# A change to a kernel

A Trainium2 kernel in Tile. Each change is traced through the code before it is run; then its result is given, and at the end why.

## The inputs

From the reference program:

~~~python
D_MODEL = 1024
BATCH = 1
SEQ = 256
DEPTH = 2
GRID_W = 64
CTX_LEN = 256
MIX = 256
N_BRANCH = 4
RET_HEADS = 4
RET_HEAD_DIM = MIX // RET_HEADS
CHUNK = 128
POOL_WINDOWS = (2, 4, 8, 16)
POOL_GROUP = MIX // len(POOL_WINDOWS)
FFT_GROUPS = 4
FFT_GROUP_DIM = MIX // FFT_GROUPS
D_FF = -(-8 * D_MODEL // (3 * 256)) * 256
IN_WIDTH = 9 * MIX + N_BRANCH * D_MODEL
ROPE_BASE = 10000.0
EPS = 1e-6
kernel_name = 'hybrid_retention_conv_fourier_pool_dit_block'
_drawn_inputs = setup_inputs
def setup_inputs(seed: int = 0) -> dict:
    key = jax.random.key(seed)
    ks = jax.random.split(key, 16)
    nrm = lambda k, shape, s: jax.random.normal(k, shape, jnp.float32) * s
    base_decay = jnp.asarray(np.log(2.0 ** (5 + np.arange(RET_HEADS)) - 1.0).astype(np.float32))
    return {
        'x': nrm(ks[0], (BATCH, SEQ, D_MODEL), 1.0),
        'c': nrm(ks[1], (BATCH, D_MODEL), 1.0),
        'ctx': nrm(ks[2], (BATCH, CTX_LEN, D_MODEL), 1.0),
        'c_ctx': nrm(ks[3], (D_MODEL,), 1.0),
        'w_mod': nrm(ks[4], (DEPTH, D_MODEL, 6 * D_MODEL), 0.5 * D_MODEL ** -0.5),
        'b_mod': nrm(ks[5], (DEPTH, 6 * D_MODEL), 0.02),
        'norm_g': 1.0 + nrm(ks[6], (DEPTH, 4, D_MODEL), 0.02),
        'w_in': nrm(ks[7], (DEPTH, D_MODEL, IN_WIDTH), D_MODEL ** -0.5),
        'ret_decay': base_decay[None, None, :] + nrm(ks[8], (DEPTH, 2, RET_HEADS), 0.1),
        'conv_w': nrm(ks[9], (DEPTH, 3, MIX), 3 ** -0.5),
        'pool_w': nrm(ks[10], (DEPTH, len(POOL_WINDOWS), POOL_GROUP, POOL_GROUP), POOL_GROUP ** -0.5),
        'pool_scale': 1.0 + nrm(ks[11], (DEPTH, MIX), 0.02),
        'w_branch': nrm(ks[12], (DEPTH, N_BRANCH, MIX, D_MODEL), MIX ** -0.5),
        'w_o': nrm(ks[13], (DEPTH, D_MODEL, D_MODEL), D_MODEL ** -0.5),
        'ffn_w_up': nrm(ks[14], (DEPTH, D_MODEL, 2 * D_FF), D_MODEL ** -0.5),
        'ffn_w_down': nrm(ks[15], (DEPTH, D_FF, D_MODEL), D_FF ** -0.5),
    }
def setup_inputs(seed=0):
    import zlib
    import numpy as np
    out = dict(_drawn_inputs(seed))
    spreads = {}
    factors = {}
    for name, (base, spread) in spreads.items():
        noise = np.random.default_rng([zlib.crc32(name.encode()), seed]).standard_normal(out[name].shape)
        drawn = base * np.exp(spread * noise) if base else spread * noise
        out[name] = __import__('jax').numpy.asarray(drawn.astype(out[name].dtype))
    for name, factor in factors.items():
        out[name] = (out[name] * factor).astype(out[name].dtype)
    return out
~~~

## The kernel

This version passes the check below. Parts that the changes do not touch are left out, as marked.

~~~python
from contextlib import ExitStack
import concourse.bass as bass
import concourse.tile as tile
from concourse import mybir
from concourse._compat import with_exitstack
F32 = mybir.dt.float32
F32R = mybir.dt.float32r
BF16 = mybir.dt.bfloat16
AF = mybir.ActivationFunctionType
ALU = mybir.AluOpType
AX = mybir.AxisListType
PSUM = bass.MemoryType.PSUM
DRAM = bass.MemoryType.DRAM
P = 128
D = 1024
KC = D // P
SEQ = 256
MIX = 256
HEADS = 4
DH = 64
NBR = 4
DFF = 2816
NF = DFF // P
DEPTH = 2
EPS = 1e-6
LOG2E = 1.4426950408889634
VROW = 528
PIECE = 33
MOD_ORDER = (0, 2, 1, 3, 6, 8, 7, 9, 4, 5, 10, 11)
Q, K, V, G, BG, CG, XV, FU, PU, GATE = 0, 2, 4, 6, 8, 10, 12, 14, 16, 18
KEEP = (2, 4, 3)
SPLIT = 8
class Block:
    def __init__(self, src, name, n=1024, split=True, pool=None):
        self.src, self.name, self.n, self.split, self.pool = src, name, n, split, pool
        self.raw = self.hi = self.lo = None
        self.done = False
class Step:
    def __init__(self, blocks, fn, free=None, tick=True):
        self.blocks, self.fn, self.tick = blocks, fn, tick
        self.free = blocks if free is None else free
class Weights:
    RAW, RING, AHEAD = 3, 4, 2
    def __init__(self, nc, raw, ring, blocks):
        self.nc, self.rawp, self.ring = nc, raw, ring
        self.blocks = blocks
        self.rung = [b for b in blocks if b.split and b.pool is None]
        n = 0
        for i, b in enumerate(blocks):
            b.at, b.nth = i, n
            n += b.split
        for i, b in enumerate(self.rung):
            b.turn = i
        self.loaded = self.cut = 0
    def _load(self):
        b = self.blocks[self.loaded]
        old = self.blocks[self.loaded - self.RAW] if self.loaded >= self.RAW else None
        if old is not None and not (old.hi is not None if old.split else old.done):
            return False
        b.raw = self.rawp.tile([P, 1280], F32, tag="raw", name=f"raw_{b.name}")[:, : b.n]
        self.nc.sync.dma_start(b.raw, b.src)
        self.loaded += 1
        return True
    def _split(self):
        b = self.blocks[self.cut]
        if b.split:
# ... lines 67 to 74 left out
            b.hi = pool.tile([P, n], F32R, tag=tag[0], name=f"hi_{b.name}")[:, : b.n]
            b.lo = pool.tile([P, n], F32R, tag=tag[1], name=f"lo_{b.name}")[:, : b.n]
# ... lines 77 to 80 left out
    def _due(self, upto):
        return self.blocks[self.cut].nth <= self.blocks[upto].nth + self.AHEAD
    def pump(self, upto):
        more = True
        while more:
            more = False
            while self.loaded < len(self.blocks) and self._load():
                more = True
            while self.cut < self.loaded and self._due(upto) and self._split():
                more = True
        assert self.cut > upto, (self.cut, upto)
@with_exitstack
def kernel_body(ctx: ExitStack, tc: tile.TileContext, a: dict, out: bass.AP):
    ctx.enter_context(tc.manual_schedule())
    nc = tc.nc
    def pool(name, bufs=1, stack=ctx, **kw):
        return stack.enter_context(tc.tile_pool(name=name, bufs=bufs, reuse_waits="tile", **kw))
    cst = pool("cst")
    dram = pool("scr", space=DRAM)
    sm = pool("sm", 4)
    md = pool("md")
# ... lines 102 to 108 left out
    def bank(tag, name, shape=None):
        t = banks[tag].tile([P, 512], F32, tag=tag, name=name)
        return t if shape is None else cut(t, shape)
    def cut(t, shape):
        n = 1
        for x in shape:
            n *= x
        t = t[:, :n]
        if len(shape) == 2:
            t = t.rearrange("p (a b) -> p a b", b=shape[1])
        if len(shape) == 3:
            t = t.rearrange("p (a b c) -> p a b c", b=shape[1], c=shape[2])
        return t
    def load(pl, shape, src, name, eng=None, **kw):
        t = pl.tile(shape, F32, name=name, **kw)
        (eng or nc.sync).dma_start(t, src)
        return t
    def split(hi, lo, src):
        nc.scalar.activation(hi, src, AF.Copy)
        nc.vector.tensor_tensor(lo, src, hi.bitcast(F32), op=ALU.subtract)
    def mm3(ps, st, mv, first, last):
        nc.tensor.matmul(ps, lhsT=st[0], rhs=mv[0], start=first, stop=False)
        nc.tensor.matmul(ps, lhsT=st[0], rhs=mv[1], start=False, stop=False)
        nc.tensor.matmul(ps, lhsT=st[1], rhs=mv[0], start=False, stop=last)
    sides = []
    def tick():
        for g in list(sides):
            if next(g, "end") == "end":
                sides.remove(g)
    cin = load(cst, [P, 2, KC], a["c_in"], "cin")
    start = ExitStack()
    x0 = pool("x0", stack=start)
    ident = load(cst, [P, P], a["c_ident"], "ident", nc.scalar)
    bcol = load(cst, [P, DEPTH, 4, KC], a["b_col"], "bcol", nc.scalar)
    gcol = load(cst, [P, DEPTH, 2, KC], a["g_col"], "gcol", nc.scalar)
# ... lines 144 to 148 left out
    mhalf = cst.tile([P, 4], F32, name="mhalf")
    nc.vector.memset(mhalf, -0.5)
    two = cst.tile([P, 2 * PIECE], F32, name="two")
    nc.vector.memset(two, 2.0)
    cs = cst.tile([P, KC, 32], F32, name="cs")
    nc.vector.memset(cs, 0.0)
    csig = cst.tile([P, 2, KC], F32, name="csig")
# ... lines 156 to 158 left out
    gscr = dram.tile([DEPTH, P, 512], F32, name="gscr")
    def mod_mm(l, g, k, half, raw):
        if (l, g) not in mods:
            mods[l, g] = bank("m", f"modps{l}{g}")
        ps = mods[l, g]
        for j in range(2):
            q = 2 * half + j
            nc.tensor.matmul(
                ps[32 * q : 32 * q + 32, :],
                lhsT=cs[:, k, :],
                rhs=raw[:, j * 512 : (j + 1) * 512],
                start=(k == 0),
                stop=(k == KC - 1),
            )
    def mod_tiles(l, g):
        return [cst.tile([P, 2, KC], F32, name=f"{n}{l}{g}") for n in ("am", "sh")]
    def mod_cols(l, g, half, tiles, rows):
        pt = bank("b", f"modt{l}{g}{half}", [4, 64])
        hs = slice(64 * half, 64 * half + 64)
        for cb in range(4):
            nc.tensor.transpose(pt[:, cb, :], rows[hs, cb * P : (cb + 1) * P], ident[hs, hs])
        am, sh = tiles
        ks = slice(4 * half, 4 * half + 4)
        for s in range(2):
            b = [bcol[:, l, 2 * g + kind, ks] for kind in range(2)]
            nc.vector.tensor_tensor(sh[:, s, ks], pt[:, :, s], b[0], op=ALU.add)
            nc.vector.tensor_tensor(am[:, s, ks], pt[:, :, 32 + s], b[1], op=ALU.add)
            nc.vector.scalar_tensor_tensor(
                am[:, s, ks], am[:, s, ks], 1.0, gcol[:, l, g, ks], op0=ALU.add, op1=ALU.mult
            )
    def mod_end(l, g):
        if g < 2:
            rows = md.tile([P, 512], F32, tag="rows", name="modrows")
# ... lines 192 to 197 left out
        else:
# ... lines 199 to 203 left out
            yield
    def mod_steps(l, g):
        res = []
        for k in range(KC):
            bl = [Block(a["w_mod"][l, g, k, h], f"mod{l}{g}{k}{h}", split=False) for h in range(2)]
            def fn(k=k, bl=bl):
                for h in range(2):
                    mod_mm(l, g, k, h, bl[h].raw)
                if k == KC - 1:
                    sides.append(mod_end(l, g))
            res.append(Step(bl, fn, tick=False))
        return res
    def gate_row(pl, l, which, s):
        t = pl.tile([P, 2, 512], F32, tag="grow", name=f"grow{l}{which}{s}", bufs=1)
        row = gscr[l, 64 * which + s : 64 * which + s + 1, :]
        nc.sync.dma_start(t, bass.AP(row.tensor, row.offset, [[0, P], [32 * 512, 2], [1, 512]]))
        return t.rearrange("p a b -> p (a b)")
    vscr = [dram.tile([DEPTH * HEADS, VROW], F32, name=f"vscr{i}") for i in range(2)]
    kdec = cst.tile([P, DEPTH, 2, 2, HEADS], F32, name="kdec")
    def decays():
        n = 18
        t = lambda name: cst.tile([P, n], F32, name=name)
        neg, mag, e, den, s, s2, pol, lg = (t(x) for x in ("dneg", "dmag", "de", "dden", "ds", "ds2", "dpol", "dlg"))
        nc.vector.tensor_scalar(neg, rd, -1.0, None, op0=ALU.mult)
        nc.vector.tensor_tensor(mag, neg, rd, op=ALU.min)
        nc.vector.tensor_scalar(mag, mag, LOG2E, None, op0=ALU.mult)
        nc.gpsimd.tensor_tensor(e, two[:, :n], mag, op=ALU.pow)
        yield
        nc.vector.tensor_scalar(den, e, 2.0, None, op0=ALU.add)
        nc.vector.reciprocal(den, den)
        nc.vector.tensor_tensor(s, e, den, op=ALU.mult)
        nc.vector.tensor_tensor(s2, s, s, op=ALU.mult)
        nc.vector.tensor_scalar(pol, s2, 1.0 / 19.0, None, op0=ALU.mult)
        for c in (17, 15, 13, 11, 9, 7, 5, 3):
            nc.vector.scalar_tensor_tensor(pol, pol, 1.0 / c, s2, op0=ALU.add, op1=ALU.mult)
        nc.vector.scalar_tensor_tensor(pol, pol, 1.0, s, op0=ALU.add, op1=ALU.mult)
        nc.vector.tensor_scalar(neg, rd, 0.0, None, op0=ALU.min)
        nc.vector.scalar_tensor_tensor(lg, pol, -2.0, neg, op0=ALU.mult, op1=ALU.add)
        nc.vector.tensor_scalar(lg, lg, LOG2E, None, op0=ALU.mult)
        y = cst.tile([P, 2 * PIECE], F32, name="dy")
        nc.vector.tensor_scalar(y, e12[:, 0, :], lg[:, 0:1], None, op0=ALU.mult)
        nc.vector.scalar_tensor_tensor(y, e12[:, 1, :], lg[:, 1:2], y, op0=ALU.mult, op1=ALU.add)
        ky = cst.tile([P, DEPTH, 2, 2, HEADS], F32, name="dky")
        for l in range(DEPTH):
            for jt in range(2):
                for d in range(2):
                    c0 = 2 + (l * 2 + d) * HEADS
                    nc.vector.tensor_scalar(
                        ky[:, l, jt, d, :], lg[:, c0 : c0 + HEADS], kexp[:, jt, d : d + 1], None, op0=ALU.mult
                    )
        v = cst.tile([P, 2 * PIECE], F32, name="dv")
        kf = ky.rearrange("p a b c d -> p (a b c d)")
        nc.gpsimd.tensor_tensor(kdec.rearrange("p a b c d -> p (a b c d)"), two[:, :32], kf, op=ALU.pow)
        nc.gpsimd.tensor_tensor(v, two, y, op=ALU.pow)
        yield
        for i in range(2):
            nc.sync.dma_start(
                vscr[i].rearrange("a (b c) -> (a b) c", c=PIECE), v[:, i * PIECE : (i + 1) * PIECE]
            )
    def square(src, acc):
        junk = sm.tile([P, 512], BF16, tag="junk", name="junk", bufs=1)
        nc.scalar.activation(junk, src, AF.Square, scale=1.0 / 32.0, accum_out=acc)
    def rstd2(ss):
        ms = sm.tile([P, 1], F32, tag="ms", name="ms")
        nc.vector.tensor_scalar(ms, ss[:, 0:1], ss[:, 1:2], EPS, op0=ALU.add, op1=ALU.add)
        r = sm.tile([P, 1], F32, tag="rs", name="rs")
        nc.gpsimd.tensor_tensor(r, ms, mhalf[:, 0:1], op=ALU.pow)
        return r
    def pair(name):
        return sm.tile([P, 2], F32, tag="ss", name=name, bufs=6)
    halves = [slice(0, 512), slice(512, 1024)]
    def modulate(src, s, k, am, sh, h, on_act):
        sl = slice(s * SEQ, (s + 1) * SEQ)
        f = sm.tile([P, SEQ], F32, tag="hf", name="hf", bufs=3)
        sc, b = am[:, s, k : k + 1], sh[:, s, k : k + 1]
        if on_act:
            nc.scalar.activation(f, src, AF.Identity, scale=sc, bias=b)
        else:
            nc.vector.tensor_scalar(f, src, sc, b, op0=ALU.mult, op1=ALU.add)
        split(h[0][k][:, sl], h[1][k][:, sl], f)
    def new_h(T, name):
        return [
            [hp.tile([P, T], F32R, tag=f"h{x}{k}", name=f"{name}{x}{k}") for k in range(KC)]
            for x in ("hi", "lo")
        ]
    xs = {}
    right = {}
    def chain(l, which, s, acc, ptag, h):
        gp = right["g"]
        grow = gate_row(gp, l, which, s)
        ts = (2 * s, 2 * s + 1)
        last = l == DEPTH - 1 and which == 1
        big = lambda name: gp.tile([P, 1024], F32, tag="big", name=name)
# ... lines 297 to 304 left out
        xn = {}
        for t in ts:
# ... lines 307 to 318 left out
            r = rstd2(ss)
            xn[t] = prod[t]
            nc.vector.tensor_scalar(xn[t], xs[t], r[:, 0:1], None, op0=ALU.mult)
            yield
        if last:
            return
        am, sh = mods[l, 1] if which == 0 else mods[l + 1, 0]
        for k in range(KC):
            pt = bank(ptag, f"xt{l}{which}{s}{k}")[:, :SEQ]
            for i, t in enumerate(ts):
                nc.tensor.transpose(pt[:, i * P : (i + 1) * P], xn[t][:, k * P : (k + 1) * P], ident)
            modulate(pt, s, k, am, sh, h, k % 2 == 1)
            if k % 2 == 1:
                yield
    def drain(g):
        for _ in g:
            pass
    def mixer(l, h, hnext):
        T = 512 if l == 0 else 256
        NS = T // SEQ
        NT = T // P
        ptag = ["b"]
        outer, early, late = ExitStack(), ExitStack(), ExitStack()
        P_ = {}
        steps = []
        def rt(tag, shape, name, bufs=1):
            n = 1
            for x in shape:
                n *= x
            return cut(P_["t"].tile([P, n], F32, tag=tag, name=name, bufs=bufs), shape)
        def ot(shape, name):
            return cut(P_["o"].tile([P, T + 32], F32, tag="o", name=name), shape)
        br, fix = [], {}
        vt = []
        def begin():
            bp = pool(f"br{l}", stack=outer)
            P_["m"] = pool(f"mg{l}", 2, stack=outer)
            P_["t"] = pool(f"rt{l}", stack=early)
            P_["o"] = pool(f"op{l}", 5, stack=early)
            for i in range(NBR):
                br.append([[bp.tile([P, T], F32R, name=f"br{l}{i}{c}{x}") for c in range(2)] for x in range(2)])
            t = P_["t"]
            fix["rope"] = load(t, [P, 2, SEQ], a["c_rope"], f"rope{l}")
            fix["inv"] = load(t, [P, 2, SEQ], a["c_inv"], f"inv{l}")
            fix["fcs"] = load(t, [P, 2 * P], a["c_fd"], f"fcs{l}")
            fix["fcn"] = load(t, [P, 2, 2, SEQ], a["c_fn"], f"fcn{l}")
            pw = t.tile([P, 2, P], F32, name=f"pw{l}")
            nc.vector.memset(pw, 0.0)
            for c in range(2):
                for j in range(2):
                    b = slice(j * DH, (j + 1) * DH)
                    nc.sync.dma_start(pw[b, c, b], a["pool_w"][l, 2 * c + j])
            fix["pw"] = pw
            vt.extend(rt(f"v{s}", [2, HEADS, DH], f"v{l}{s}") for s in range(2))
            fix["kt"] = rt("kt", [2, MIX], f"kt{l}")
        def proj(blk, name, ks=range(KC), ps=None, cols=slice(0, T)):
            if ps is None:
                ps = bank(ptag[0], name)[:, :T]
            for k in ks:
                sl = slice(k * P, (k + 1) * P)
                mm3(
                    ps[:, cols],
                    (blk.hi[:, sl], blk.lo[:, sl]),
                    (h[0][k][:, cols], h[1][k][:, cols]),
                    k == 0,
                    k == KC - 1,
                )
            return ps
        def center(ps, t):
            v3 = ps.rearrange("p (h d) -> p h d", d=DH)
            vm = sm.tile([P, HEADS], F32, tag="vm", name=f"vm{l}{t}")
            nc.vector.tensor_reduce(vm, v3, axis=AX.X, op=ALU.add)
            nc.vector.scalar_tensor_tensor(
                vt[t // 2][:, t % 2],
                vm.unsqueeze(2).to_broadcast([P, HEADS, DH]),
                -1.0 / DH,
                v3,
                op0=ALU.mult,
                op1=ALU.add,
            )
        def kv_ctx(blks):
            ps = [bank("b", f"kvps{t}") for t in range(2)]
            for k in range(KC):
                sl = slice((k % 2) * 512, (k % 2 + 1) * 512)
                w = blks[k // 2]
                for t in range(2):
                    ts = slice(SEQ + t * P, SEQ + (t + 1) * P)
                    mm3(ps[t], (h[0][k][:, ts], h[1][k][:, ts]), (w.hi[:, sl], w.lo[:, sl]), k == 0, k == KC - 1)
            for t in range(2):
                nc.scalar.activation(fix["kt"][:, t, :], ps[t][:, :MIX], AF.Copy)
                center(ps[t][:, MIX:], 2 + t)
        def v_step(blks):
            ps = [bank("b", f"vps{l}{i}", [2, MIX]) for i in range(NT // 2)]
            for t in range(NT):
                ts = slice(t * P, (t + 1) * P)
                for k in range(KC):
                    sl = slice((k % 4) * MIX, (k % 4 + 1) * MIX)
                    w = blks[k // 4]
                    mm3(
                        ps[t // 2][:, t % 2, :],
                        (h[0][k][:, ts], h[1][k][:, ts]),
                        (w.hi[:, sl], w.lo[:, sl]),
                        k == 0,
                        k == KC - 1,
                    )
                center(ps[t // 2][:, t % 2, :], t)
# ... lines 425 to 438 left out
        def g_step(blk, c):
            ps = proj(blk, f"gps{l}{c}")
            gs = rt("g", [T], f"g{l}{c}", 2)
            nc.scalar.activation(gs, ps, AF.Sigmoid)
            nc.vector.tensor_tensor(gs, gs, ps, op=ALU.mult)
            qk["g", c] = gs
            sides.append(retention(c))
        def vrow(i, hh, at, dims):
            row = vscr[i][l * HEADS + hh : l * HEADS + hh + 1, 0:1]
            return bass.AP(row.tensor, row.offset + at, dims)
        def retention(c):
            kT, qT, gs, kt = qk["k", c], qk["q", c], qk["g", c], fix["kt"]
            off = [slice(j * DH, (j + 1) * DH) for j in range(2)]
            qd = rt("qd", [2, SEQ], f"qd{l}{c}")
            dm = [rt(f"dm{j}", [2, SEQ], f"dm{l}{c}{j}") for j in range(2)]
            for j in range(2):
# ... lines 455 to 485 left out
            nc.vector.tensor_tensor(qd, qd, qT[:, :SEQ].unsqueeze(1).to_broadcast([P, 2, SEQ]), op=ALU.mult)
            def scores(s):
                sl = slice(s * SEQ, (s + 1) * SEQ)
                am = []
                for j in range(2):
                    pss = bank("a", f"sc{l}{c}{s}{j}", [2, SEQ])
                    for jt in range(2):
                        lo = s * SEQ + jt * P
                        nc.tensor.matmul(
                            pss[:, jt, :], lhsT=kT[off[j], lo : lo + P], rhs=qT[off[j], sl], start=True, stop=True
                        )
                    m = rt("am", [2, SEQ], "am", 3)
                    nc.vector.tensor_tensor(m, pss, dm[j][:, :, ::-1], op=ALU.mult)
                    am.append(m)
                return am
            def heads(s, am):
                sl = slice(s * SEQ, (s + 1) * SEQ)
                py = bank("a", f"y{l}{c}{s}")[:, :SEQ]
                n = 4 if s == 0 else 2
                for j in range(2):
                    todo = [(vt[s][:, jt, 2 * c + j, :], am[j][:, jt, :]) for jt in range(2)]
                    if s == 0:
                        todo += [(st[off[j], d * DH : (d + 1) * DH], qd[off[j], d, :]) for d in range(2)]
                    for i, (lhs, rhs) in enumerate(todo):
                        nc.tensor.matmul(py[off[j], :], lhsT=lhs, rhs=rhs, start=(i == 0), stop=(i == n - 1))
                ys = rt("ys", [2, SEQ], "ys", 2)
                nc.scalar.activation(ys[:, 0, :], py, AF.Square)
                nc.vector.tensor_tensor(ys[:, 1, :], py, gs[:, sl], op=ALU.mult)
                return ys
            def variance(s, ys):
                pv = bank("a", f"var{l}{c}{s}", [2, 2])
                for t in range(2):
                    nc.tensor.matmul(
                        pv[:, t, :], lhsT=ys[:, 0, t * P : (t + 1) * P], rhs=bsel, start=True, stop=True
                    )
                ms = sm.tile([P, 4], F32, tag="vms", name="vms")
                nc.vector.tensor_scalar(ms, pv.rearrange("p a b -> p (a b)"), EPS, None, op0=ALU.add)
                nc.gpsimd.tensor_tensor(ms, ms, mhalf, op=ALU.pow)
                rx = rt("rx", [4, DH], "rx", 2)
                nc.vector.tensor_copy(rx, ms.unsqueeze(2).to_broadcast([P, 4, DH]))
                return rx.rearrange("p a d -> p (a d)")
            def normed(s, ys, rx):
                pr = bank("a", f"yr{l}{c}{s}")[:, :SEQ]
                for t in range(2):
                    ts = slice(t * P, (t + 1) * P)
                    nc.tensor.matmul(pr[:, ts], lhsT=rx[:, ts], rhs=ident, start=True, stop=True)
                gy = ys[:, 1, :]
                nc.vector.tensor_tensor(gy, gy, pr, op=ALU.mult)
                sl = slice(s * SEQ, (s + 1) * SEQ)
                split(br[0][0][c][:, sl], br[0][1][c][:, sl], gy)
            if NS == 2:
                am1 = scores(1)
                yield
                ys1 = heads(1, am1)
                am0 = scores(0)
                yield
                ys0 = heads(0, am0)
                rx1 = variance(1, ys1)
                yield
                rx0 = variance(0, ys0)
                normed(1, ys1, rx1)
                yield
                normed(0, ys0, rx0)
            else:
                am0 = scores(0)
                yield
                ys0 = heads(0, am0)
                yield
                rx0 = variance(0, ys0)
                yield
                normed(0, ys0, rx0)
        def fourier(blk, c):
            ps = proj(blk, f"fu{l}{c}")
            u = ot([T], "fu")
            nc.scalar.activation(u, ps, AF.Copy)
            def rest():
                yield
                pf = []
                for s in range(NS):
                    pa = bank("a", f"fa{l}{c}{s}", [2, 2 * P])
                    for t in range(2):
                        lo = s * SEQ + t * P
                        nc.tensor.matmul(pa[:, t, :], lhsT=u[:, lo : lo + P], rhs=fix["fcs"], start=True, stop=True)
                    pf.append(ot([2, 2 * P], "pf") if NS == 2 else rt("pf", [2, 2 * P], "pf", 2))
                    nc.scalar.activation(pf[s], pa, AF.Copy)
                yield
                for s in range(NS):
                    pb = bank("a", f"fb{l}{c}{s}")[:, :SEQ]
                    for n in range(4):
                        t, j = n // 2, n % 2
                        nc.tensor.matmul(
                            pb,
                            lhsT=pf[s][:, t, j * P : (j + 1) * P],
                            rhs=fix["fcn"][:, t, j, :],
                            start=(n == 0),
                            stop=(n == 3),
                        )
                    sl = slice(s * SEQ, (s + 1) * SEQ)
                    split(br[2][0][c][:, sl], br[2][1][c][:, sl], pb)
            sides.append(rest())
        PW = SEQ + 16
        def pooling(blk, c):
            ps = proj(blk, f"pu{l}{c}")
            up = ot([NS, PW], "up")
# ... lines 590 to 612 left out
            def rest():
                yield
                pm = bank("a", f"pm{l}{c}")[:, :T]
                nc.tensor.matmul(
                    pm, lhsT=fix["pw"][:, c, :], rhs=z.rearrange("p s n -> p (s n)"), start=True, stop=True
                )
                f = rt("pmf", [T], "pmf")
                nc.scalar.activation(f, pm, AF.Copy, scale=chan[:, l, c, 3:4])
                split(br[3][0][c], br[3][1][c], f)
            sides.append(rest())
        r3 = lambda x: x.rearrange("p (s n) -> p s n", n=SEQ)
        cv = {}
        def conv_cg(blk, c):
            ps = proj(blk, f"cg{l}{c}")
            cv["c"] = ot([T], "cgs")
            nc.scalar.activation(cv["c"], ps, AF.Copy)
        def conv_xv(blk, c):
            ps = proj(blk, f"xv{l}{c}")
            u = ot([NS, SEQ + 2], "cu")
# ... lines 632 to 640 left out
            cv["w"] = w
        def conv_bg(blk, c):
            ps = proj(blk, f"bg{l}{c}")
            w = cv["w"]
            nc.vector.tensor_tensor(w, w, ps, op=ALU.mult)
            split(br[1][0][c], br[1][1][c], w)
        def w_in(cb):
            return Block(a["w_in"][l, cb], f"in{l}{cb}")
        def add(fn, cb, *args):
            b = w_in(cb)
            steps.append(Step([b], lambda: fn(b, *args)))
        def add_many(fn, bl):
            steps.append(Step(bl, lambda: fn(bl)))
        def set_tag(t):
            ptag[0] = t
        def conv_steps():
            for c in range(2):
                add(conv_cg, CG + c, c)
                add(conv_xv, XV + c, c)
                add(conv_bg, BG + c, c)
        def v_steps():
            add_many(v_step, [Block(a["w_v"][l, i], f"v{l}{i}") for i in range(2)])
        def qkg_steps():
            for c in range(2):
                add(rotated, K + c, False, c)
                add(rotated, Q + c, True, c)
                add(g_step, G + c, c)
        steps.append(Step([], begin, tick=False))
        if l == 0:
            v_steps()
            qkg_steps()
            for c in range(2):
                add(pooling, PU + c, c)
            for c in range(2):
                add(fourier, FU + c, c)
            conv_steps()
        else:
            steps.append(Step([], lambda: set_tag("a"), tick=False))
            for c in range(2):
                add(conv_cg, CG + c, c)
                add(conv_xv, XV + c, c)
                if c == 1:
                    steps.append(Step([], lambda: set_tag("b"), tick=False))
                add(conv_bg, BG + c, c)
            for c in range(2):
                add(pooling, PU + c, c)
            add_many(kv_ctx, [Block(a["w_kv"][i], f"kv{i}") for i in range(4)])
            v_steps()
            qkg_steps()
            for c in range(2):
                add(fourier, FU + c, c)
        mg, merged, mgc = {}, {}, {}
        acc = {}
        def gate(blk, m, i):
            ps = proj(blk, f"gate{l}{m}{i}")
            sg = P_["m"].tile([P, T], F32, tag="sg", name="sg", bufs=3)
            nc.scalar.activation(sg, ps, AF.Sigmoid)
            pb = bank("b", f"pb{l}{m}{i}")[:, :T]
            for c in range(2):
                sl = slice(1024 + c * P, 1024 + (c + 1) * P)
                mm3(pb, (blk.hi[:, sl], blk.lo[:, sl]), (br[i][0][c], br[i][1][c]), c == 0, c == 1)
            if m not in mg:
                mg[m] = P_["m"].tile([P, T], F32, tag="mg", name="mg")
                nc.vector.tensor_tensor(mg[m], sg, pb, op=ALU.mult)
            else:
                nc.vector.tensor_tensor(sg, sg, pb, op=ALU.mult)
                nc.vector.tensor_tensor(mg[m], mg[m], sg, op=ALU.add)
        def close_early():
            early.close()
            P_["l"] = pool(f"lt{l}", 2, stack=late)
            if l == 0:
                xp = pool("xp", side="right")
                right["g"] = pool("gp", 2, side="right")
                for t in range(4):
                    src = a["x"] if t < 2 else a["ctx"]
                    xs[t] = load(xp, [P, D], src[(t % 2) * P : (t % 2 + 1) * P, :], f"xr{t}")
            P_["k"] = pool(f"kp{l}", KEEP[l], stack=late)
        def merge(m):
            if NS == 2:
                mgc[m] = P_["l"].tile([P, SEQ], F32, tag=f"mgc{m}", name=f"mgc{m}", bufs=1)
                nc.scalar.activation(mgc[m], mg[m][:, SEQ:], AF.Copy)
            n = 2 if l == 0 else KEEP[1]
            mh = P_["l"].tile([P, SEQ], F32R, tag="mh", name="mh", bufs=n)
            ml = P_["l"].tile([P, SEQ], F32R, tag="ml", name="ml", bufs=n)
            split(mh, ml, mg.pop(m)[:, :SEQ])
            merged[m] = (mh, ml)
        cmerged = {}
        def wo(blk, m, ts, base, tag, src=merged):
            for t in ts:
                if t not in acc:
                    tags = tag if isinstance(tag, str) else tag[t % 2]
                    acc[t] = [bank(tags[n], f"wo{l}{t}{n}") for n in range(2)]
                sl = slice((t - base) * P, (t - base + 1) * P)
                st = [x[:, sl] for x in src[m]]
                for n in range(2):
                    mm3(acc[t][n], st, (blk.hi[:, halves[n]], blk.lo[:, halves[n]]), m == 0, m == KC - 1)
        order = [(m, i) for m in range(KC) for i in (1, 3, 2, 0)]
        if l == 1:
            order = [(0, 1), (0, 3), (0, 2), (1, 1), (1, 3), (1, 2), (0, 0), (1, 0)] + order[8:]
        def wo_block(m, name, hold):
            return Block(a["w_o"][l, m], f"{name}{l}{m}", pool=(lambda: P_.get("k")) if hold else None)
        def start_chain(s, tag):
            def fn():
                sides.append(chain(l, 0, s, acc, tag, hnext()))
            return Step([], fn, tick=False)
        def held(which, ks, ts, base, tag):
            bl = [wo_block(k, which, True) for k in ks]
            for t in ts:
                for b, k in zip(bl, ks):
                    st = Step([b] if t == ts[0] else [], lambda b=b, k=k, t=t: wo(b, k, (t,), base, tag))
                    st.free = [b] if t == ts[-1] else []
                    steps.append(st)
        def lat_wo(m):
            b = wo_block(m, "wo", False)
            steps.append(Step([b], lambda: wo(b, m, (0, 1), 0, "aa")))
        order = [(m, i) for m in range(KC) for i in (1, 3, 2, 0)]
        if l == 1:
            order = [(0, 1), (0, 3), (0, 2), (1, 1), (1, 3), (1, 2), (0, 0), (1, 0)] + order[8:]
        seen, due = {}, []
        for m, i in order:
            b = Block(a["w_gate"][l, m, i], f"gt{l}{m}{i}", 1280)
            steps.append(Step([b], lambda b=b, m=m, i=i: gate(b, m, i)))
            if due and due[0][1] == 0:
                lat_wo(due.pop(0)[0])
            due = [(x, n - 1) for x, n in due]
# ... lines 766 to 777 left out
        else:
            assert [x for x, _ in due] == [KC - 1]
            def ctx_split(k):
                hi = P_["l"].tile([P, SEQ], F32R, tag="chi", name="chi", bufs=2)
                lo = P_["l"].tile([P, SEQ], F32R, tag="clo", name="clo", bufs=2)
                split(hi, lo, mgc[k])
                cmerged[k] = (hi, lo)
            def wo_ctx(b, k, ts):
                wo(b, k, ts, 2, ("bb", "bm"), cmerged)
            steps.append(Step([], lambda: ctx_split(0), tick=False))
# ... lines 788 to 804 left out
        def close():
            late.close()
            outer.close()
        return steps, close
    def ffn(l, h, hnext, before):
        T = 512 if l == 0 else 256
        NS = T // SEQ
        outer, early, late = ExitStack(), ExitStack(), ExitStack()
        P_ = {}
        sh_, sl_, sc_ = [], [], []
        steps = []
        def begin():
            P_["s"] = pool(f"s{l}", stack=outer)
            if l == DEPTH - 1:
                P_["k"] = pool(f"fk{l}", KEEP[2], stack=outer)
            P_["t"] = pool(f"ft{l}", 2, stack=early)
        pps = {}
        def up_mm(blk, b, cols, tag):
            if b not in pps:
                pps[b] = bank(tag, f"up{l}{b}")[:, :T]
            for k in range(KC):
                sl = slice(k * P, (k + 1) * P)
                mm3(
                    pps[b][:, cols],
                    (blk.hi[:, sl], blk.lo[:, sl]),
                    (h[0][k][:, cols], h[1][k][:, cols]),
                    k == 0,
                    k == KC - 1,
                )
        sgs = {}
        def up_a(f):
            sg = P_["t"].tile([P, T], F32, tag="sg", name="fsg")
            nc.scalar.activation(sg, pps[f], AF.Sigmoid)
            nc.vector.tensor_tensor(sg, sg, pps[f], op=ALU.mult)
            sgs[f] = sg
        def up_u(f):
            sg, u = sgs.pop(f), pps[NF + f]
            sf = P_["t"].tile([P, SEQ], F32, tag="sf", name="sf")
            nc.vector.tensor_tensor(sf, sg[:, :SEQ], u[:, :SEQ], op=ALU.mult)
            if NS == 2:
                sc = P_["s"].tile([P, SEQ], F32, name=f"sc{f}")
                nc.vector.tensor_tensor(sc, sg[:, SEQ:], u[:, SEQ:], op=ALU.mult)
                sc_.append(sc)
            hi = P_["s"].tile([P, SEQ], F32R, name=f"shi{f}")
            lo = P_["s"].tile([P, SEQ], F32R, name=f"slo{f}")
# ... lines 850 to 852 left out
        def up_block(b):
            return Block(a["w_up"][l, b], f"up{l}{b}")
        fs = list(range(NF))
# ... lines 856 to 863 left out
                def fn(f=f, b=b, blk=blk):
                    up_mm(blk, b, ctx_, None)
                    (up_a if b == f else up_u)(f)
# ... lines 867 to 873 left out
                def fn(f=f, b=b, blk=blk):
                    up_mm(blk, b, slice(0, T), "b")
                    (up_a if b == f else up_u)(f)
# ... lines 877 to 880 left out
        def ctx_split(k):
            hi = P_["c"].tile([P, SEQ], F32R, tag="chi", name="chi")
            lo = P_["c"].tile([P, SEQ], F32R, tag="clo", name="clo")
            split(hi, lo, sc_[k])
            csplit[k] = (hi, lo)
        def down(blk, k, ts):
            part = {}
            for t in ts:
# ... lines 889 to 898 left out
        def down_block(k, pl=None):
            return Block(a["w_down"][l, k], f"dn{l}{k}", pool=pl)
        def mid():
            early.close()
            P_["c"] = pool(f"fc{l}", 3, stack=late)
        def start_chain(s, tag):
            def fn():
                hn = hnext() if hnext else None
                sides.append(chain(l, 1, s, acc, tag, hn))
            return Step([], fn, tick=False)
# ... lines 909 to 935 left out
        def close():
            late.close()
            early.close()
            outer.close()
        return steps, close
    def drain_sides():
        while sides:
            tick()
    def weave(steps, extra, first, every=1):
        res, extra = [], list(extra)
        n = 0
        for st in steps:
            res.append(st)
            if st.blocks and st.tick:
                n += 1
                if n > first and extra:
                    res.append(extra.pop(0))
        assert not extra
        return res
    h = {}
    def get_h(key, T):
        def fn():
            if key not in h:
                h[key] = new_h(T, f"h{key}")
            return h[key]
        return fn
    first = [
        [Block(a["w_mod"][0, 0, k, half], f"mod00{k}{half}", split=False) for k in range(KC)] for half in range(2)
    ]
    h0 = get_h(0, 512)()
    xn, xt = {}, {}
    def x_load(ts):
        for t in ts:
            src = a["x"] if t < 2 else a["ctx"]
            xn[t] = load(x0, [P, D], src[(t % 2) * P : (t % 2 + 1) * P, :], f"x{t}")
    def x_norm(ts):
        for t in ts:
            ss = pair("ss0")
            for n in range(2):
                square(xn[t][:, halves[n]], ss[:, n : n + 1])
            r = rstd2(ss)
            nc.vector.tensor_scalar(xn[t], xn[t], r[:, 0:1], None, op0=ALU.mult)
    def x_turn(s):
        for k in range(KC):
            pt = bank("a", f"x0t{s}{k}")[:, :SEQ]
            for i, t in enumerate((2 * s, 2 * s + 1)):
                nc.tensor.transpose(pt[:, i * P : (i + 1) * P], xn[t][:, k * P : (k + 1) * P], ident)
            xt[s, k] = x0.tile([P, SEQ], F32, name=f"x0s{s}{k}")
            nc.vector.tensor_copy(xt[s, k], pt)
    steps = []
    tiles = mod_tiles(0, 0)
    def mod_first(half, k):
        mod_mm(0, 0, k, half, first[half][k].raw)
        if k == KC - 1:
            hs = slice(64 * half, 64 * half + 64)
            rows = md.tile([P, 512], F32, tag="rows", name="modrows")
            nc.scalar.activation(rows[hs], mods[0, 0][hs], AF.Copy)
            mod_cols(0, 0, half, tiles, rows)
            for s in range(2):
                for kk in range(4 * half, 4 * half + 4):
                    modulate(xt[s, kk], s, kk, *tiles, h0, kk % 2 == 1)
    plan = {
        (0, 0): lambda: x_load((0, 1)),
        (0, 2): lambda: x_load((2, 3)),
        (0, 4): lambda: x_norm((0, 1)),
        (0, 5): lambda: x_turn(0),
        (0, 6): lambda: x_norm((2, 3)),
        (0, 7): lambda: x_turn(1),
    }
    for half in range(2):
        for k in range(KC):
            def fn(half=half, k=k):
                if (half, k) in plan:
                    plan[half, k]()
                mod_first(half, k)
            steps.append(Step([first[half][k]], fn, tick=False))
    def started():
        sides.append(decays())
        start.close()
    steps.append(Step([], started, tick=False))
    mix0, end0 = mixer(0, h0, get_h("m0", 512))
    steps += weave(mix0, mod_steps(0, 1) + mod_steps(0, 2), 14)
    ff0_h = get_h("m0", 512)
    parts = {}
    class Later:
        def __init__(self, key):
            self.key = key
        def __getitem__(self, i):
            return h[self.key][i]
    ff0, end1 = ffn(0, Later("m0"), get_h("f0", 512), end0)
    steps += weave(ff0, mod_steps(1, 0) + mod_steps(1, 1) + mod_steps(1, 2), 8)
    mix1, end2 = mixer(1, Later("f0"), get_h("m1", 256))
    n = next(i for i, st in enumerate(mix1) if st.blocks and st.blocks[0].name.startswith("kv"))
    mix1.insert(n, Step([], drain_sides, tick=False))
    mix1.insert(0, Step([], end1, tick=False))
    steps += mix1
    ff1, end3 = ffn(1, Later("m1"), None, end2)
    steps += ff1
    blocks, had = [], set()
    for st in steps:
        for b in st.blocks:
            if id(b) not in had:
# ... lines 1038 to 1040 left out
    for st in steps:
# ... lines 1042 to 1061 left out
    rows = v["b_mod"].reshape(DEPTH, 12, 512)[:, [4, 5, 10, 11]]
    d["b_row"] = c(np.repeat(rows, 32, axis=1))
    rows = v["norm_g"][:, [1, 3]].reshape(DEPTH, 4, 512)
# ... lines 1065 to 1120 left out
def kernel(**inputs):
# ... lines 1122 to 1127 left out
    for name, x in feed.items():
        arrays[f"in_{name}"] = x
        args[name] = nc.dram_tensor(f"in_{name}", x.shape, mybir.dt.from_np(x.dtype), kind="ExternalInput").ap()
    out = nc.dram_tensor("out_0", (SEQ, D), F32, kind="ExternalOutput").ap()
# ... lines 1132 to 1136 left out
~~~

## The check

Each version is built for the chip and then run in the instruction-level simulator with its race detector on. The run must end, and the outputs must be finite and agree with the reference within bounds. A version can fail by a data race, a semaphore race, a deadlock, NaN or inf, wrong values, a read of memory that it has not written, or a refusal by the build. The simulator fills memory that was never written with NaN and refuses most reads of bytes that still belong to an earlier tile. Tile gives a tile its slot at its first write; tiles of one tag take their slots in the order in which the code first writes them, while other ready work may be reordered; a deadlock over slots is found when the kernel is built. The race detector takes semaphore waits and drains, with what follows from them, as order. Queue order serves between TensorE's matmuls and transposes, except in the row-tile case below; on another engine it does not order a compute instruction's write after an earlier compute instruction's read, whatever the distance. It also counts as data races, when nothing orders them, two engines on one PSUM bank and 32-partition quadrant, reads included; two matmuls from different row tiles of one tiling mode into one bank and quadrant; and two Pool instructions in which different Q7 cores both read or both write the same 16 partitions, the cores being counted from each operand's start partition. A wait on an engine's compute instruction covers its earlier compute instructions. Most reads of SBUF or PSUM bytes last written under another tensor's name are refused, padding included.

## Change 1, to the kernel above

~~~diff
--- before.py
+++ after.py
@@ -131,10 +131,11 @@
         nc.tensor.matmul(ps, lhsT=st[0], rhs=mv[1], start=False, stop=False)
         nc.tensor.matmul(ps, lhsT=st[1], rhs=mv[0], start=False, stop=last)
     sides = []
-    def tick():
-        for g in list(sides):
-            if next(g, "end") == "end":
-                sides.remove(g)
+    def tick(n=2):
+        for g in sides[:n]:
+            sides.remove(g)
+            if next(g, "end") != "end":
+                sides.append(g)
     cin = load(cst, [P, 2, KC], a["c_in"], "cin")
     start = ExitStack()
     x0 = pool("x0", stack=start)
@@ -254,6 +255,7 @@
         v = cst.tile([P, 2 * PIECE], F32, name="dv")
         kf = ky.rearrange("p a b c d -> p (a b c d)")
         nc.gpsimd.tensor_tensor(kdec.rearrange("p a b c d -> p (a b c d)"), two[:, :32], kf, op=ALU.pow)
+        yield
         nc.gpsimd.tensor_tensor(v, two, y, op=ALU.pow)
         yield
         for i in range(2):
@@ -272,15 +274,19 @@
     def pair(name):
         return sm.tile([P, 2], F32, tag="ss", name=name, bufs=6)
     halves = [slice(0, 512), slice(512, 1024)]
-    def modulate(src, s, k, am, sh, h, on_act):
+    def modulate(todo, s, am, sh, h):
         sl = slice(s * SEQ, (s + 1) * SEQ)
-        f = sm.tile([P, SEQ], F32, tag="hf", name="hf", bufs=3)
-        sc, b = am[:, s, k : k + 1], sh[:, s, k : k + 1]
-        if on_act:
-            nc.scalar.activation(f, src, AF.Identity, scale=sc, bias=b)
-        else:
-            nc.vector.tensor_scalar(f, src, sc, b, op0=ALU.mult, op1=ALU.add)
-        split(h[0][k][:, sl], h[1][k][:, sl], f)
+        fs = []
+        for n, (k, src) in enumerate(todo):
+            f = sm.tile([P, SEQ], F32, tag="hf", name="hf", bufs=4)
+            sc, b = am[:, s, k : k + 1], sh[:, s, k : k + 1]
+            if n % 4 == 1:
+                nc.scalar.activation(f, src, AF.Identity, scale=sc, bias=b)
+            else:
+                nc.vector.tensor_scalar(f, src, sc, b, op0=ALU.mult, op1=ALU.add)
+            fs.append(f)
+        for (k, _), f in zip(todo, fs):
+            split(h[0][k][:, sl], h[1][k][:, sl], f)
     def new_h(T, name):
         return [
             [hp.tile([P, T], F32R, tag=f"h{x}{k}", name=f"{name}{x}{k}") for k in range(KC)]
@@ -323,13 +329,15 @@
         if last:
             return
         am, sh = mods[l, 1] if which == 0 else mods[l + 1, 0]
-        for k in range(KC):
-            pt = bank(ptag, f"xt{l}{which}{s}{k}")[:, :SEQ]
-            for i, t in enumerate(ts):
-                nc.tensor.transpose(pt[:, i * P : (i + 1) * P], xn[t][:, k * P : (k + 1) * P], ident)
-            modulate(pt, s, k, am, sh, h, k % 2 == 1)
-            if k % 2 == 1:
-                yield
+        for k0 in range(0, KC, 2):
+            todo = []
+            for k in (k0, k0 + 1):
+                pt = bank(ptag, f"xt{l}{which}{s}{k}")[:, :SEQ]
+                for i, t in enumerate(ts):
+                    nc.tensor.transpose(pt[:, i * P : (i + 1) * P], xn[t][:, k * P : (k + 1) * P], ident)
+                todo.append((k, pt))
+            modulate(todo, s, am, sh, h)
+            yield
     def drain(g):
         for _ in g:
             pass
@@ -358,19 +366,20 @@
             for i in range(NBR):
                 br.append([[bp.tile([P, T], F32R, name=f"br{l}{i}{c}{x}") for c in range(2)] for x in range(2)])
             t = P_["t"]
+            vt.extend(rt(f"v{s}", [2, HEADS, DH], f"v{l}{s}") for s in range(2))
+            fix["kt"] = rt("kt", [2, MIX], f"kt{l}")
+            fix["pw"] = t.tile([P, 2, P], F32, name=f"pw{l}")
+            nc.vector.memset(fix["pw"], 0.0)
+        def fixed():
+            t = P_["t"]
             fix["rope"] = load(t, [P, 2, SEQ], a["c_rope"], f"rope{l}")
             fix["inv"] = load(t, [P, 2, SEQ], a["c_inv"], f"inv{l}")
             fix["fcs"] = load(t, [P, 2 * P], a["c_fd"], f"fcs{l}")
             fix["fcn"] = load(t, [P, 2, 2, SEQ], a["c_fn"], f"fcn{l}")
-            pw = t.tile([P, 2, P], F32, name=f"pw{l}")
-            nc.vector.memset(pw, 0.0)
             for c in range(2):
                 for j in range(2):
                     b = slice(j * DH, (j + 1) * DH)
-                    nc.sync.dma_start(pw[b, c, b], a["pool_w"][l, 2 * c + j])
-            fix["pw"] = pw
-            vt.extend(rt(f"v{s}", [2, HEADS, DH], f"v{l}{s}") for s in range(2))
-            fix["kt"] = rt("kt", [2, MIX], f"kt{l}")
+                    nc.sync.dma_start(fix["pw"][b, c, b], a["pool_w"][l, 2 * c + j])
         def proj(blk, name, ks=range(KC), ps=None, cols=slice(0, T)):
             if ps is None:
                 ps = bank(ptag[0], name)[:, :T]
@@ -533,27 +542,17 @@
                 nc.vector.tensor_tensor(gy, gy, pr, op=ALU.mult)
                 sl = slice(s * SEQ, (s + 1) * SEQ)
                 split(br[0][0][c][:, sl], br[0][1][c][:, sl], gy)
-            if NS == 2:
-                am1 = scores(1)
+            yield
+            am = {}
+            for s in range(NS - 1, -1, -1):
+                am[s] = scores(s)
                 yield
-                ys1 = heads(1, am1)
-                am0 = scores(0)
+                am[s] = heads(s, am[s])
                 yield
-                ys0 = heads(0, am0)
-                rx1 = variance(1, ys1)
-                yield
-                rx0 = variance(0, ys0)
-                normed(1, ys1, rx1)
-                yield
-                normed(0, ys0, rx0)
-            else:
-                am0 = scores(0)
-                yield
-                ys0 = heads(0, am0)
-                yield
-                rx0 = variance(0, ys0)
-                yield
-                normed(0, ys0, rx0)
+            rx = {s: variance(s, am[s]) for s in am}
+            yield
+            for s in am:
+                normed(s, am[s], rx[s])
         def fourier(blk, c):
             ps = proj(blk, f"fu{l}{c}")
             u = ot([T], "fu")
@@ -668,17 +667,20 @@
         steps.append(Step([], begin, tick=False))
         if l == 0:
             v_steps()
+            steps.append(Step([], fixed, tick=False))
             qkg_steps()
+            conv_steps()
             for c in range(2):
                 add(pooling, PU + c, c)
             for c in range(2):
                 add(fourier, FU + c, c)
-            conv_steps()
         else:
             steps.append(Step([], lambda: set_tag("a"), tick=False))
             for c in range(2):
                 add(conv_cg, CG + c, c)
                 add(conv_xv, XV + c, c)
+                if c == 0:
+                    steps.append(Step([], fixed, tick=False))
                 if c == 1:
                     steps.append(Step([], lambda: set_tag("b"), tick=False))
                 add(conv_bg, BG + c, c)
@@ -941,15 +943,16 @@
     def drain_sides():
         while sides:
             tick()
-    def weave(steps, extra, first, every=1):
-        res, extra = [], list(extra)
-        n = 0
+    def weave(steps, extra, first, last):
+        res, extra, n, put = [], list(extra), 0, 0
+        total = len(extra)
         for st in steps:
             res.append(st)
             if st.blocks and st.tick:
                 n += 1
-                if n > first and extra:
+                while extra and put < total * (n - first) / (last - first):
                     res.append(extra.pop(0))
+                    put += 1
         assert not extra
         return res
     h = {}
@@ -988,33 +991,36 @@
         mod_mm(0, 0, k, half, first[half][k].raw)
         if k == KC - 1:
             hs = slice(64 * half, 64 * half + 64)
-            rows = md.tile([P, 512], F32, tag="rows", name="modrows")
+            rows = md.tile([P, 512], F32, tag=("rows", "gain")[half], name="modrows")
             nc.scalar.activation(rows[hs], mods[0, 0][hs], AF.Copy)
             mod_cols(0, 0, half, tiles, rows)
-            for s in range(2):
-                for kk in range(4 * half, 4 * half + 4):
-                    modulate(xt[s, kk], s, kk, *tiles, h0, kk % 2 == 1)
+    def hidden0(s, half):
+        modulate([(k, xt[s, k]) for k in range(4 * half, 4 * half + 4)], s, *tiles, h0)
+    decay = decays()
     plan = {
-        (0, 0): lambda: x_load((0, 1)),
-        (0, 2): lambda: x_load((2, 3)),
-        (0, 4): lambda: x_norm((0, 1)),
-        (0, 5): lambda: x_turn(0),
-        (0, 6): lambda: x_norm((2, 3)),
-        (0, 7): lambda: x_turn(1),
+        (0, 2): [lambda: next(decay)],
+        (0, 4): [lambda: x_load((0, 1)), lambda: next(decay)],
+        (1, 0): [lambda: x_norm((0, 1))],
+        (1, 1): [lambda: x_turn(0)],
+        (1, 2): [lambda: hidden0(0, 0), lambda: x_load((2, 3))],
+        (1, 6): [lambda: x_norm((2, 3)), lambda: next(decay)],
+        (1, 7): [lambda: x_turn(1), lambda: hidden0(1, 0)],
     }
     for half in range(2):
         for k in range(KC):
             def fn(half=half, k=k):
-                if (half, k) in plan:
-                    plan[half, k]()
+                for f in plan.get((half, k), []):
+                    f()
                 mod_first(half, k)
             steps.append(Step([first[half][k]], fn, tick=False))
     def started():
-        sides.append(decays())
+        for s in range(2):
+            hidden0(s, 1)
+        sides.append(decay)
         start.close()
     steps.append(Step([], started, tick=False))
     mix0, end0 = mixer(0, h0, get_h("m0", 512))
-    steps += weave(mix0, mod_steps(0, 1) + mod_steps(0, 2), 14)
+    steps += weave(mix0, mod_steps(0, 1) + mod_steps(0, 2) + mod_steps(1, 0), 4, 52)
     ff0_h = get_h("m0", 512)
     parts = {}
     class Later:
@@ -1023,7 +1029,7 @@
         def __getitem__(self, i):
             return h[self.key][i]
     ff0, end1 = ffn(0, Later("m0"), get_h("f0", 512), end0)
-    steps += weave(ff0, mod_steps(1, 0) + mod_steps(1, 1) + mod_steps(1, 2), 8)
+    steps += weave(ff0, mod_steps(1, 1) + mod_steps(1, 2), 5, 42)
     mix1, end2 = mixer(1, Later("f0"), get_h("m1", 256))
     n = next(i for i, st in enumerate(mix1) if st.blocks and st.blocks[0].name.startswith("kv"))
     mix1.insert(n, Step([], drain_sides, tick=False))
~~~

### Trace

1. Hunks in order.
 - `tick(n=2)`: advances at most two generators and rotates them.
 - `decays`: one more `yield`, between the kdec and v powers.
 - `modulate`: takes a list; tag `hf` goes from 3 to 4 bufs.
 - `chain`: transposes in pairs, two `bank(ptag)` tiles per group.
 - `begin` / `fixed`: the loads of rope, inv, fcs, fcn and pool_w move into `fixed`.
 - `retention`: new order of scores, heads, variance, normed (tags am, ys, rx, bank a).
 - `mixer(0)`: conv steps move before pooling and fourier; `fixed` placed after v (l=0) or after the first conv_xv (l=1).
 - `weave`: proportional spacing; mod(1,0) moves into mixer 0.
 - Startup: rows use tags rows/gain; `plan` is re-timed and `decay` is advanced from it.

2. `decays`. Three `next(decay)` calls, at (0,2), (0,4) and (1,6), stop after the e, kdec and v powers. The fourth, from `sides`, issues the `vscr` DMAs. `sides` holds only decay when v_step ticks, so the stores precede `sides.append(retention(c))` at the fourth ticking step. kdec and v are written before any retention read. This closes.

3. `modulate`. Startup calls pass four items, so four `hf` tiles are live before the first `split`; with `bufs=4` they fit. The next call's first `hf` waits for the first split of the previous call, which is already issued. `chain` passes two. Operands keep legal engines: transposes land in PSUM and are read by ACT and DVE only. `hidden0(0, 0)` at (1,2) follows `x_turn(0)` at (1,1), and the tiles for half 0 were filled by `mod_cols` at (0,7). `hidden0(1, 0)` follows `x_turn(1)` in one list, and half 1 runs in `started`, after (1,7). Closed.

4. `fixed`. For l=0 it sits before `qkg_steps`, and its first possible user, rotated, comes after. For l=1 it comes after xv0, before pooling and rotated. `nc.vector.memset(fix["pw"], 0.0)` is still written before the DMAs. Closed.

5. `weave` over mixer 0: 24 extras, `put < 24*(n-4)/48`. Extra j goes in at n = 5+2j, so the first is at 5, the eighth at 19, and the last (j=23) at 51. The ninth, which opens the next "m" tile, comes two ticks after `mod_end(0,1)` is appended. Mixer 0 has 17 projection steps plus 32 gates and the latent wo steps, so 51 is reached. mod_end's body is partly left out, so its exact read of the bank is not judged.

6. Retention for l=0, NS=2. Let h be the number of yields in the left-out lines. The loop `for s in range(NS - 1, -1, -1)` gives these calls of the generator:
 - 2+h: `scores(1)`
 - 3+h: `heads(1)`, which allocates ys
 - 4+h: `scores(0)`
 - 5+h: `heads(0)`, a second ys
 - 6+h: both `variance`
 - 7+h: both `normed`, the last accesses of both ys.

7. When does the second retention start? `qkg_steps` is K0 Q0 G0 K1 Q1 G1. v is ticking step 1, so retention(0) is appended at step 4 and retention(1) at step 7. The run loop is left out, but `if st.blocks and st.tick` and the gate order fit one tick per step. Decay has gone by then, and no mod_end appears before n=19. At most two generators are in `sides`, so n=2 does not slow either. Retention(0) makes call k at tick 3+k, and retention(1) makes call k at tick 6+k.

8. Are two ys slots enough, given `ys = rt("ys", [2, SEQ], "ys", 2)`? The tag is shared by both c.
 - tick 6+h: c=0 heads(1), slot 1.
 - tick 8+h: c=0 heads(0), slot 2.
 - tick 9+h: c=0 variance; then c=1 call 3+h, `heads(1)`, whose third ys needs slot 1.
 - tick 10+h: c=0 `normed(1, ...)`, where `nc.vector.tensor_tensor(gy, gy, pr, op=ALU.mult)` and the split still use slot 1.
 The third tile is thus first written while slot 1 has accesses still to be issued.

9. Could the engines get past it? The third tile gets its slot at `nc.scalar.activation(ys[:, 0, :], py, AF.Square)`, which waits for the release of the first. The next write, `nc.vector.tensor_tensor(ys[:, 1, :], py, gs[:, sl], ...)`, sits on the Vector queue ahead of c=0's gy multiply. The Trainium skill's page "PSUM — Partial Sum Buffer" calls ScalarE and VectorE queues strict FIFO. The Vector engine waits for a release that its own later instruction must give: a cycle.

10. Was that count safe before? The old calls were h+1 scores1, h+2 heads1 with scores0, h+3 heads0, h+4 normed1, h+5 normed0. With lag 3, c=1's heads1 fell at h+5, after c=0's normed1 at h+4, and its heads0 at h+6, after normed0. The old schedule fits two slots exactly, which also supports one tick per step. The new one lengthens the ys lifetime from two calls to four while the lag stays 3.

11. Other tags there. am has 3 bufs: c=1 scores(1) falls at tick 8+h, after c=0 heads(0) issued its readers in that same tick, since c=0 is ahead in the list. rx has 2: c=0 uses both at tick 9+h and reads them at 10+h; c=1 variance comes at 12+h. Neither blocks.

12. Layer 1 and tick(2). Count G0 as step 0, so r1 joins at 3, f0 at 4, f1 at 5, and gate (0,2) is step 8. With h=0: tick 4 gives r0, r1; 5 gives f0, r1; 6 gives f1, f0; 7 gives r1, f1; 8 gives f0, r1; 9 gives f1. The fourier `rest` needs three calls before it writes br[2], so f1 ends at tick 9, while gate (0,2) reads `br[i][0][c]` at step 8. That would be a read of an unwritten tile. Before, ticks 5, 6 and 7 sufficed. It is a second fault, later in the program.

13. Weighing. The ys slot cycle in layer 0 comes first in program order, holds for every h, and is found when slots are assigned in the build. The unwritten br[2] in layer 1 is the rival. Both rest on one tick per step, which the left-out loop would have to contradict. The forecast is a deadlock over the ys slots.

Verdict before the run: it deadlocks (chance of passing: 13 in 100).

### Result

The version deadlocked.

~~~text
DeadlockException: Deadlock detected!
Tile qd01_918 (needed by I-921, InstDMACopy from kernel.py::465) is waiting for a slot of tag 'qd' of pool 'rt0' (bufs=1); all of that tag's slots are held by qd00_761.
If the tiles on a line above must be live at the same time, raise bufs= for their tag or give some of them another tag.
  line 1138, in kernel: with tile.TileContext(nc) as tc:
~~~

## Trying a fix

The message says that qd01 needs the single qd slot of pool rt0 while qd00 holds it. Line 465 is likely a table DMA in the left-out lines of `retention`. With h yields left out, `heads(0)`, the last reader of qd00, moved from call h+3 to h+5. G0 and G1 are ticking steps 4 and 7, so call k of retention(0) falls at tick 3+k, and retention(1) writes qd01 at tick 7. The reader comes at 8+h. The `yield` before `am = {}` and the one after `heads` set this off. Dropping both restores h+3 and puts `normed` at h+5, which also frees ys in time, without more space. The layer 1 fault of step 12, br[2] read before its last fourier writes it, needs a wider tick too: two retentions and two fouriers make four.

~~~diff
--- before.py
+++ after.py
@@ -132,5 +132,5 @@
         nc.tensor.matmul(ps, lhsT=st[1], rhs=mv[0], start=False, stop=last)
     sides = []
-    def tick(n=2):
+    def tick(n=4):
         for g in sides[:n]:
             sides.remove(g)
@@ -543,5 +543,4 @@
                 sl = slice(s * SEQ, (s + 1) * SEQ)
                 split(br[0][0][c][:, sl], br[0][1][c][:, sl], gy)
-            yield
             am = {}
             for s in range(NS - 1, -1, -1):
@@ -549,5 +548,4 @@
                 yield
                 am[s] = heads(s, am[s])
-                yield
             rx = {s: variance(s, am[s]) for s in am}
             yield
~~~

The last qd read and last scores return to their old calls, and both `normed` calls precede the ys write of retention(1) at tick 8+h. Four advances let the last fourier finish at tick 7 before gate (0,2) at step 8. No space is added. Left unknown are the banks open in the left-out ffn steps while `chain` now takes two at once, and the new startup and weave order, so a hidden second fault is quite possible. Chance of passing: 62 in 100.

The patched version passed the check.

The pass confirms the `qd` cause and patch together. It does not test the `tick` hunk alone, so step 12's fault stays unproven, and the patched version was not run on a chip. The patch cures the fault. It gives up the leading yield, the yield after `heads`, and the limit of two generators per tick. That line 465 is a table DMA, and that `qd01` is written at tick 7, are guesses at left-out lines. The try puts `normed` one call too late: with both yields gone, `scores(1)` is call h+1, `heads(1)` with `scores(0)` h+2, `heads(0)` with both `variance` h+3, and both `normed` h+4, not h+5.

## Why change 1 failed

Under `manual_schedule`, a tile of a single-slot tag may be first written only after the last use of its predecessor has been issued, if that use is on the same engine or depends on work queued behind the write. The rule comes from the allocator: slots go out at first write, and under `manual_schedule` a later instruction on the same engine, or one that depends on work queued behind the earlier one, must not be the one that frees what the earlier one waits for. Before the change, the shorter body and the three-step gap between the two `g_step` calls protected the slot, provided that the unseen setup does not write `qd` much before its last yield.

On a chip. The build stops while the instructions are being ordered, so no program exists and nothing reaches a chip.

The trace in hindsight. The trace reached the deadlock by a neighbouring tag, not the one named. Steps 6 to 8 decided it: their call and tick numbers recount correctly, and the same table gives the `qd` clash.

Step 11 is incomplete: it tests only am and rx, and skips the single-slot `qd` and `dm`.

Step 13 is false: "The ys slot cycle in layer 0 comes first in program order". The third ys is written at tick 9+h, `qd01` by 7+h.

Step 10's "supports one tick per step" is inference; the run loop is left out, so steps 7 to 12 rest on it.

No run showed the ys cycle or step 12's late `br[2]`. By the same count the patched version has neither: the third ys comes at tick 8+h, one tick after the first retention's `normed` at 7+h, and four advances end the last fourier at tick 7.

To carry over. When a change lengthens an interleaved generator or delays its last reads, list every tag that two instances share, the bufs=1 ones first. For each, compare the first write of the tile that reuses a slot with the last use of the tile that held it: with one slot that is the next tile, with two the one after, if the tiles are released in the order of their first writes.
